# A change to a kernel

A Trainium2 kernel in Tile. Each change is traced through the code before it is run; then its result is given, and at the end why.

## The inputs

From the reference program:

~~~python
D_MODEL = 1024
BATCH = 1
SEQ = 256
DEPTH = 2
HEAD_DIM = 64
ROPE_THETA = 10000.0
GRID_W = 64
Q_BLOCK = 128
EPS = 1e-6
NEG_INF = -1e30
DA_HEADS = 4
GQ_HEADS = 8
GQ_KV = 2
DIL_GROUPS = ((128, 1), (512, 4), (2048, 16))
DIL_HEADS = 8
WIN_BLOCK = 64
NA_HEADS = 8
NA_ROWS = 8
NA_COLS = 16
NA_QC = 16
NA_KC_BLK = NA_QC + NA_COLS
N_BRANCH = 4
BRANCH_W = 512
D_FF = 2816
CONV_W = 3
A_QK = DA_HEADS * 2 * HEAD_DIM
A_V = DA_HEADS * 2 * HEAD_DIM
B_Q = GQ_HEADS * HEAD_DIM
B_KV = GQ_KV * HEAD_DIM
C_QKV = len(DIL_GROUPS) * DIL_HEADS * HEAD_DIM
D_QKV = NA_HEADS * HEAD_DIM
GATE_W = N_BRANCH * D_MODEL
PART_SIZES = (A_QK, A_QK, A_V, B_Q, B_KV, B_KV, C_QKV, C_QKV, C_QKV, D_QKV, D_QKV, D_QKV, GATE_W)
N_IN = sum(PART_SIZES)
kernel_name = 'hybrid_gated_mixer_encoder'
_drawn_inputs = setup_inputs
def setup_inputs(seed: int = 0) -> dict:
    key = jax.random.key(seed)
    ks = jax.random.split(key, 16)
    def nrm(k, shape, scale):
        return jax.random.normal(k, shape, jnp.float32) * scale
    return {
        'x': nrm(ks[0], (BATCH, SEQ, D_MODEL), 1.0),
        'norm1_g': 1.0 + nrm(ks[1], (DEPTH, D_MODEL), 0.02),
        'w_in': nrm(ks[2], (DEPTH, D_MODEL, N_IN), D_MODEL ** -0.5),
        'qk_g': 1.0 + nrm(ks[3], (DEPTH, N_BRANCH, 2, HEAD_DIM), 0.02),
        'lam': nrm(ks[4], (DEPTH, 4, HEAD_DIM), 0.1),
        'subln_g': 1.0 + nrm(ks[5], (DEPTH, 2 * HEAD_DIM), 0.02),
        'rpb': nrm(ks[6], (DEPTH, NA_HEADS, 2 * NA_ROWS - 1, 2 * NA_COLS - 1), 0.1),
        'w_branch': nrm(ks[7], (DEPTH, N_BRANCH, BRANCH_W, D_MODEL), BRANCH_W ** -0.5),
        'w_out': nrm(ks[8], (DEPTH, D_MODEL, D_MODEL), D_MODEL ** -0.5),
        'norm2_g': 1.0 + nrm(ks[9], (DEPTH, D_MODEL), 0.02),
        'w_up': nrm(ks[10], (DEPTH, D_MODEL, 2 * D_FF), D_MODEL ** -0.5),
        'conv_w': nrm(ks[11], (DEPTH, CONV_W, 2 * D_FF), CONV_W ** -0.5),
        'conv_b': nrm(ks[12], (DEPTH, 2 * D_FF), 0.02),
        'w_down': nrm(ks[13], (DEPTH, D_FF, D_MODEL), D_FF ** -0.5),
    }
def setup_inputs(seed=0):
    import zlib
    import numpy as np
    out = dict(_drawn_inputs(seed))
    spreads = {}
    factors = {'qk_g': 3.715, 'subln_g': 4.483, 'rpb': 4.034, 'norm2_g': 2.8, 'conv_b': 2.818}
    for name, (base, spread) in spreads.items():
        noise = np.random.default_rng([zlib.crc32(name.encode()), seed]).standard_normal(out[name].shape)
        drawn = base * np.exp(spread * noise) if base else spread * noise
        out[name] = jnp.asarray(drawn.astype(out[name].dtype))
    for name, factor in factors.items():
        out[name] = (out[name] * factor).astype(out[name].dtype)
    return out
~~~

## The kernel

This version passes the check below.

~~~python
import math
from contextlib import ExitStack
import numpy as np
import concourse.bass as bass
import concourse.tile as tile
from concourse import mybir
from concourse.masks import make_identity
F32 = mybir.dt.float32
F32R = mybir.dt.float32r
AF = mybir.ActivationFunctionType
ALU = mybir.AluOpType
AX = mybir.AxisListType
DM = 1024
S = 256
DEPTH = 2
HD = 64
DFF = 2816
N_IN = 12544
EPS = 1e-6
BIG = 1e30
AQ, AK, AV, BQ, BKV, CQ, CK, CV, DQ, DK, DV, GATES = (
    0, 512, 1024, 1536, 2048, 2304, 3840, 5376, 6912, 7424, 7936, 8448)
MA, MB, MC, MD = range(4)
LOAD_AHEAD = 3
def constants():
    i = np.arange(256)
    tok = 64 * (i % 4) + 4 * (i // 4 % 16) + i // 64
    tile_tok = tok.reshape(2, 128).T
    def angles(pos, dim):
        inv = np.float32(10000.0) ** (-(np.arange(0, dim, 2, dtype=np.float32) / np.float32(dim)))
        return (pos.astype(np.float32)[..., None] * inv.astype(np.float32)).astype(np.float32)
    def half_split(a):
        c, s = np.cos(a), np.sin(a)
        return np.concatenate([c, c], -1), np.concatenate([-s, s], -1)
    rope = np.zeros((128, 2, 2, 2, 64), np.float32)
    rope[:, 0, 0], rope[:, 0, 1] = half_split(angles(tile_tok, 64))
    cr, sr = half_split(angles(tile_tok // 64, 32))
    cc, sc = half_split(angles(tile_tok % 64, 32))
    rope[:, 1, 0] = np.concatenate([cr, cc], -1)
    rope[:, 1, 1] = np.concatenate([sr, sc], -1)
    p = np.arange(128)
    cb = 2 * np.arange(2)[None] + p[:, None] // 64
    c = 16 * cb + p[:, None] // 4 % 4 * 4 + p[:, None] // 16 % 4
    kc = np.clip(16 * cb - 8, 0, 32)[..., None] + np.arange(32)
    start = np.clip(c - 8, 0, 48)[..., None]
    maskd = np.where((kc >= start) & (kc < start + 16), 0.0, BIG).astype(np.float32)
    maskc = np.zeros((128, 2, 384), np.float32)
    cls = p // 4 % 4
    same = np.where(cls[:, None] == cls[None, :64], 0.0, BIG)
    for a in range(2):
        maskc[:, a, :256] = np.where(np.abs(tile_tok[:, a][:, None] - tok[None]) <= 64, 0.0, BIG)
        maskc[:64, a, 320:] = same[:64]
        maskc[64:, a, 256:320] = same[64:]
    perm = np.zeros((128, 128), np.float32)
    perm[64 * (p // 64) + 16 * (3 - p % 4) + 15 - (4 * (p // 4 % 4) + p // 16 % 4), p] = 1.0
    return np.concatenate([rope.reshape(128, -1), maskd.reshape(128, -1), perm], 1), maskc
def half(a, t):
    return a[..., t * 128:(t + 1) * 128]
def four(p):
    return p.rearrange("p (k n) -> p k n", k=4)
class Trunk:
    def __init__(self, tc, ctx, d):
        self.tc, self.nc, self.d = tc, tc.nc, d
        pool = lambda name, bufs, **kw: ctx.enter_context(tc.tile_pool(name=name, bufs=bufs, **kw))
        self.cp = pool("consts", 1)
        self.wp = pool("weights", 5)
        self.ap = pool("acts", 1)
        self.tp = pool("temps", 2)
        self.pp = pool("psum", 1, space=bass.MemoryType.PSUM)
        self.n = 0
        self.pairs = set()
        self.hold = {}
        self.late = set()
        self.jobs = []
        self.sched = {}
    def name(self, s):
        self.n += 1
        return f"{s}_{self.n}"
    def sb(self, pool, tag, shape, dt=F32, bufs=None):
        kw = {} if bufs is None else {"bufs": bufs}
        return pool.tile(shape, dt, tag=tag, name=self.name(tag), **kw)
    def t4(self, shape, dt=F32):
        return self.sb(self.ap, "t4", shape, dt, bufs=14)
    def ps(self, tag, shape=(128, 512)):
        bufs = {"mm": 4, "s": 1, "tp": 2, "o": 1}[tag]
        return self.pp.tile(list(shape), F32, tag=tag, name=self.name(tag), bufs=bufs)
    def small(self, tag, cols, bufs=4):
        return self.sb(self.tp, "sm_" + tag, [128, cols], F32, bufs=bufs)
    def setup(self):
        nc, d = self.nc, self.d
        self.x = self.cp.tile([128, 2, DM], F32, tag="x", name="x")
        self.ident = self.cp.tile([128, 128], F32, tag="ident", name="ident")
        make_identity(nc, self.ident)
        self.mhalf = self.cp.tile([128, 8], F32, tag="mhalf", name="mhalf")
        nc.gpsimd.memset(self.mhalf, -0.5)
        self.cst = self.cp.tile([128, 704], F32, tag="cst", name="cst")
        self.maskc = self.cp.tile([128, 2, 384], F32, tag="maskc", name="maskc")
        self.rope = self.cst[:, :512].rearrange("p (m c t d) -> p m c t d", m=2, c=2, t=2)
        self.maskd = self.cst[:, 512:576].rearrange("p (t k) -> p t k", t=2)
        self.perm = self.cst[:, 576:]
        self.hTh = self.cp.tile([128, 8, S], F32R, tag="hTh", name="hTh")
        self.hTl = self.cp.tile([128, 8, S], F32R, tag="hTl", name="hTl")
        self.tab = self.cp.tile([128, 3, 2, 2, 2, 64], F32, tag="tab", name="tab")
        self.dtab = self.cp.tile([128, 64], F32, tag="dtab", name="dtab")
        self.cwT = self.cp.tile([128, 4, 44], F32, tag="cwT", name="cwT")
    def late_setup(self):
        nc, d = self.nc, self.d
        nc.sync.dma_start(self.cst, d["cst"])
        nc.sync.dma_start(self.maskc, d["maskc"])
    def dram(self, name, offset, ap):
        t = self.d[name]
        return bass.AP(t.tensor, offset, ap)
    def rows(self, name, u, c0, n):
        return self.dram(name, u * DM + c0, [[4 * DM, 16], [64 * DM, 4], [1, n]])
    def load_g(self, l, which):
        g = self.sb(self.cp, "gbc", [128, DM], F32, bufs=1)
        self.nc.sync.dma_start(g, self.dram(which, l * DM, [[0, 128], [1, DM]]))
        return g
    def rsqrt_mean(self, dst, ss, n):
        nc = self.nc
        nc.gpsimd.tensor_scalar(dst, ss, EPS, None, op0=ALU.add)
        nc.gpsimd.tensor_tensor(dst, dst, self.mhalf[:, :n], ALU.pow)
    def prologue(self, l):
        nc = self.nc
        qkg = self.sb(self.cp, "qkg", [128, 4, 2, 64], F32, bufs=1)
        nc.sync.dma_start(qkg, self.dram("qk_g", l * 512, [[0, 128], [1, 512]]))
        lam = self.sb(self.cp, "lam", [128, 4, 64], F32, bufs=1)
        nc.sync.dma_start(lam, self.dram("lam", l * 256, [[0, 128], [1, 256]]))
        self.sg = self.sb(self.cp, "sg", [128, 1], F32, bufs=2)
        nc.sync.dma_start(self.sg, self.dram("subln_g", l * 128, [[1, 128], [1, 1]]))
        self.lambda_init = 0.8 - 0.6 * math.exp(-0.3 * l)
        for m in (MB, MA, MC):
            for k in range(2):
                f = 1.0
                if k == 0:
                    f = -0.125 if m == MC else 0.125
                g = qkg[:, m, k, :]
                for t in range(2):
                    nc.vector.scalar_tensor_tensor(
                        self.tab[:, m, k, 0, t, :], self.rope[:, m % 2, 0, t, :], f, g, op0=ALU.mult, op1=ALU.mult)
                    w = 16 if m == MB else 32
                    v = lambda a: a.rearrange("p (a b w) -> p a b w", b=2, w=w)
                    for b in range(2):
                        nc.vector.scalar_tensor_tensor(
                            v(self.tab[:, m, k, 1, t, :])[:, :, b, :], v(self.rope[:, m % 2, 1, t, :])[:, :, b, :], f,
                            v(g)[:, :, 1 - b, :], op0=ALU.mult, op1=ALU.mult)
        nc.vector.scalar_tensor_tensor(self.dtab, qkg[:, MD, 0, :], -0.125, qkg[:, MD, 1, :], op0=ALU.mult, op1=ALU.mult)
        pr = self.sb(self.tp, "lamp", [128, 2, 64], F32, bufs=1)
        lv = lam.rearrange("p (a b) d -> p a b d", b=2)
        nc.vector.tensor_tensor(pr, lv[:, :, 0, :], lv[:, :, 1, :], ALU.mult)
        s2 = self.small("lam", 2, 2)
        nc.vector.tensor_reduce(s2, pr, AX.X, ALU.add)
        nc.scalar.activation(s2, s2, AF.Exp)
        self.neglam = self.sb(self.cp, "neglam", [128, 1], F32, bufs=2)
        nc.vector.tensor_tensor(self.neglam, s2[:, 1:2], s2[:, 0:1], ALU.subtract)
        nc.vector.tensor_scalar(self.neglam, self.neglam, -self.lambda_init, None, op0=ALU.add)
        nc.vector.tensor_scalar(self.sg, self.sg, 1.0 - self.lambda_init, None, op0=ALU.mult)
    def bias_loads(self, l):
        self.braw = []
        for t in range(2):
            raw = self.t4([128, 8, 125])
            for s in range(2):
                cb = 2 * t + s
                off = l * 3720 + 124 + min(max(16 * cb - 8, 0), 32) - 16 * cb
                for r in range(4):
                    self.nc.sync.dma_start(raw[64 * s + 16 * r:64 * s + 16 * r + 16],
                                           self.dram("rpb", off + 31 * r, [[1, 16], [465, 8], [1, 125]]))
            self.braw.append(raw)
    def neigh_bias(self, slots=None):
        self.G = self.sb(self.ap, "G", [128, 4096], F32, bufs=1)
        self.dbias = self.G[:, :2048].rearrange("p (t h k) -> p t h k", t=2, h=8)
        for i in range(4):
            t, h = i // 2, 4 * (i % 2)
            p = self.ps(("s", "tp", "tp", "o")[i])
            self.nc.tensor.matmul(p[:, :500], self.perm, self.braw[t][:, h:h + 4, :], start=True, stop=True)
            if slots is None:
                self.bias_out(p, t, h)
            else:
                self.at(slots + i, 2, lambda p=p, t=t, h=h: self.bias_out(p, t, h, (self.last_split,)))
    def bias_out(self, p, t, h, after=None):
        base, mb = p[:], self.maskd[:, t, :]
        mk = bass.AP(mb.tensor, mb.offset, [mb.ap[0], (0, 4), (4, 8), (1, 4)])
        for j in range(4):
            rows = bass.AP(base.tensor, base.offset + 125 * j, [base.ap[0], (31, 4), (4, 8), (1, 4)])
            out = self.dbias[:, t, h + j, :].rearrange("p (u c r) -> p r c u", u=4, c=8)
            with self.behind(after):
                self.nc.vector.tensor_tensor(out, mk, rows, ALU.subtract)
    def conv_params(self, l):
        nc = self.nc
        raw = self.t4([44, 4, 128])
        nc.sync.dma_start(raw[:, 0:3, :], self.dram("conv_w", l * 3 * 2 * DFF, [[128, 44], [2 * DFF, 3], [1, 128]]))
        nc.sync.dma_start(raw[:, 3, :], self.dram("conv_b", l * 2 * DFF, [[128, 44], [1, 128]]))
        self.cwraw = raw
    def conv_transpose(self):
        p = self.ps("tp")
        for j in range(4):
            self.nc.tensor.transpose(p[:, j * 44:(j + 1) * 44], self.cwraw[:, j, :], self.ident[:44, :44])
        self.nc.vector.tensor_copy(self.cwT, p[:, :176].rearrange("p (j c) -> p j c", j=4))
    def add_jobs(self, *jobs):
        self.jobs.extend(jobs)
    def load(self, j):
        if j >= len(self.jobs):
            return
        job = self.jobs[j]
        job["w"] = self.sb(self.wp, "w", [128, 2048], F32, bufs=3)
        for dst, src in job["src"](job["w"][:]):
            self.nc.sync.dma_start(dst, src)
    def split(self, i):
        j, c = divmod(i, 2)
        if j >= len(self.jobs):
            return
        job = self.jobs[j]
        hi = self.sb(self.wp, "hi", [128, 1024], F32R, bufs=5)
        lo = self.sb(self.wp, "lo", [128, 1024], F32R, bufs=5)
        w = job["w"][:, c * 1024:(c + 1) * 1024]
        self.nc.scalar.copy(hi, w)
        self.last_split = self.nc.vector.tensor_tensor(lo, w, hi[:].bitcast(F32), ALU.subtract).ins
        job.setdefault("hl", []).append((hi, lo))
    def at(self, j, q, fn):
        self.sched.setdefault((j, q), []).append(fn)
    def fat(self, s, fn):
        j = math.floor(s)
        self.at(j, int((s - j) * 4), fn)
    def run(self):
        for j in range(1, LOAD_AHEAD):
            self.load(j)
        for i in range(3):
            self.split(i)
        for j, job in enumerate(self.jobs):
            first, second = j in self.pairs, j - 1 in self.pairs
            self.load(j + LOAD_AHEAD)
            if not second:
                self.split(2 * j + 3)
            for fn in self.sched.get((j, -1), []):
                fn()
            for q in range(4):
                src, sq = job, q
                if first:
                    src, sq = self.jobs[j + q // 2], q % 2
                elif second:
                    src, sq = self.jobs[j - 1 + q // 2], 2 + q % 2
                src["mm"](src["hl"], sq)
                if q == 1 and j not in self.late:
                    with self.behind(self.hold.get((j, 0))):
                        self.split(2 * j + (3 if second else 4))
                for fn in self.sched.get((j, q), []):
                    fn()
            if second:
                with self.behind(self.hold.get((j, 1))):
                    if j in self.late:
                        self.split(2 * j + 3)
                    self.split(2 * j + 4)
    def behind(self, last):
        stack = ExitStack()
        for i in last or ():
            stack.enter_context(self.tc.issue_after(i))
        return stack
    def mm3(self, out, xh, xl, wh, wl, first, last, stationary_w=False):
        mm = self.nc.tensor.matmul
        if stationary_w:
            mm(out, wh, xh, start=first, stop=False)
            mm(out, wl, xh, start=False, stop=False)
            mm(out, wh, xl, start=False, stop=last)
        else:
            mm(out, xh, wh, start=first, stop=False)
            mm(out, xh, wl, start=False, stop=False)
            mm(out, xl, wh, start=False, stop=last)
    def tok_block(self, src, xs, kt0, nkt, tot, out, cols, tile_major=False, local=False):
        steps = [(k, t) for k in range(nkt) for t in range(2)]
        if tile_major:
            steps = [(k, t) for t in range(2) for k in range(nkt)]
        per = len(steps) // 4
        nh = nkt // 2
        def mm(hl, q):
            xh, xl = xs()
            o = out()
            hv, lv = ([hl[h][i].rearrange("p (k n) -> p k n", k=nh) for h in range(len(hl))] for i in range(2))
            todo = steps[q * per:(q + 1) * per]
            if tile_major and isinstance(o[1], tuple) and q >= 2:
                todo = [(k, 1) for k in range(nkt)]
            for k, t in todo:
                kt = kt0 + k
                kx = k if local else kt
                h, lo = hv[k // nh], lv[k // nh]
                parts = [(o[t], 0, cols)] if not isinstance(o[t], tuple) else [(o[t][i], i * cols // 2, cols // 2) for i in range(2)]
                if tile_major and len(parts) == 2:
                    parts = [parts[q - 2]]
                for p, c0, cn in parts:
                    self.mm3(p[:, :cn], half(xh[:, kx, :], t), half(xl[:, kx, :], t), h[:, k % nh, c0:c0 + cn], lo[:, k % nh, c0:c0 + cn], kt == 0, kt == tot - 1)
        return {"src": src, "mm": mm}
    def wsrc(self, name, base, ld, row0, nkt, col0, cols):
        def src(w):
            return [(w.rearrange("p (k n) -> p k n", k=nkt),
                     self.dram(name, base + row0 * ld + col0, [[ld, 128], [128 * ld, nkt], [1, cols]]))]
        return src
    def in_block(self, l, col0, tile_major=False):
        cell = {}
        def out():
            if "o" not in cell:
                cell["o"] = [self.ps("mm"), self.ps("mm")]
            return cell["o"]
        xs = lambda: (self.hTh, self.hTl)
        for h in range(2):
            self.add_jobs(self.tok_block(self.wsrc("w_in", l * DM * N_IN, N_IN, h * 512, 4, col0, 512),
                                         xs, h * 4, 4, 8, out, 512, tile_major=tile_major))
        return cell
    def norm_vec(self, t, g, ss, n):
        nc = self.nc
        rs = self.small("nr", 1)
        nc.vector.tensor_scalar(rs, ss[:, 0:1], ss[:, 1:2], EPS, op0=ALU.add, op1=ALU.add)
        if n == 3:
            nc.vector.tensor_tensor(rs, rs, ss[:, 2:3], ALU.add)
        nc.gpsimd.tensor_tensor(rs, rs, self.mhalf[:, :1], ALU.pow)
        xn = self.t4([128, DM])
        for i in range(2):
            s = slice(i * 512, (i + 1) * 512)
            nc.vector.scalar_tensor_tensor(xn[:, s], self.x[:, t, s], rs[:, 0:1], g[i] if isinstance(g, list) else g[:, s], op0=ALU.mult, op1=ALU.mult)
        return xn
    def norm_tr(self, t, xn, by_token=False):
        for i in range(2):
            p = self.ps("mm")
            for k in range(4):
                self.nc.tensor.transpose(p[:, k * 128:(k + 1) * 128], xn[:, i * 512 + k * 128:i * 512 + (k + 1) * 128], self.ident)
            hl = [a[:, i * 4:i * 4 + 4, :] for a in (self.hTh, self.hTl)]
            if not by_token:
                last = self.evac_split([(four(p), *(half(a, t) for a in hl))])
                continue
            pv = p.rearrange("p (k u c r) -> p u k c r", k=4, u=2, c=16)
            tv = [a.rearrange("p k (r c u) -> p u k c r", r=4, c=16) for a in hl]
            last = self.evac_split([(pv[:, u], tv[0][:, 2 * t + u], tv[1][:, 2 * t + u]) for u in range(2)])
        return last
    def evac_split(self, parts, scale=None):
        nc = self.nc
        for p, h, lo in parts:
            i0 = nc.scalar.copy(h, p) if scale is None else nc.scalar.activation(h, p, AF.Copy, scale=scale)
        for p, h, lo in parts:
            if scale is None:
                i1 = nc.vector.tensor_tensor(lo, p, h.bitcast(F32), ALU.subtract)
            else:
                i1 = nc.vector.scalar_tensor_tensor(lo, p, scale, h.bitcast(F32), op0=ALU.mult, op1=ALU.subtract)
        return i0.ins, i1.ins
    def sumsq(self, t, cols, ss, i):
        junk = self.sb(self.tp, "sq", [128, 512], F32, bufs=1)
        self.nc.scalar.activation(junk[:, :cols.stop - cols.start], self.x[:, t, cols], AF.Square, scale=1.0 / 32.0,
                                  accum_out=ss[:, i:i + 1])
    def qk_vec(self, p, t, m, k, nh, res):
        nc = self.nc
        w = nh * 64
        sq = self.sb(self.tp, "sq", [128, 512], F32, bufs=1)
        nc.scalar.activation(sq[:, :w], p[:, :w], AF.Square, scale=0.125)
        rs = self.small("qr", 8)
        hv = lambda a: a.rearrange("p (h d) -> p h d", d=64)
        nc.vector.tensor_reduce(rs[:, :nh], hv(sq[:, :w]), AX.X, ALU.add)
        self.rsqrt_mean(rs[:, :nh], rs[:, :nh], nh)
        qn = self.sb(self.tp, "qn", [128, 512], F32, bufs=3)
        nc.vector.tensor_tensor(hv(qn[:, :w]), hv(p[:, :w]), rs[:, :nh].unsqueeze(2).to_broadcast([128, nh, 64]), ALU.mult)
        if m == MD:
            if k == 1:
                nc.vector.tensor_tensor(hv(qn[:, :w]), hv(qn[:, :w]),
                                        self.dtab.unsqueeze(1).to_broadcast([128, nh, 64]), ALU.mult)
        else:
            t2 = self.sb(self.tp, "t2", [128, 512], F32, bufs=1)
            hw = 16 if m == MB else 32
            rv = lambda a: a.rearrange("p (h b w) -> p h b w", b=2, w=hw)
            tv = lambda a: a.rearrange("p (a b w) -> p a b w", b=2, w=hw)
            na = 64 // (2 * hw)
            for a in range(na):
                for b in range(2):
                    o = t2[:, :w].rearrange("p (h a b w) -> p h a b w", a=na, b=2, w=hw)[:, :, a, b, :]
                    i = qn[:, :w].rearrange("p (h a b w) -> p h a b w", a=na, b=2, w=hw)[:, :, a, 1 - b, :]
                    sv = tv(self.tab[:, m, k, 1, t, :])[:, a, b, :]
                    nc.vector.tensor_tensor(o, i, sv.unsqueeze(1).to_broadcast([128, nh, hw]), ALU.mult)
            nc.vector.tensor_tensor(hv(qn[:, :w]), hv(qn[:, :w]),
                                    self.tab[:, m, k, 0, t, :].unsqueeze(1).to_broadcast([128, nh, 64]), ALU.mult)
            nc.vector.tensor_tensor(qn[:, :w], qn[:, :w], t2[:, :w], ALU.add)
        res[t] = qn
    def qk_transpose(self, res, t, dst, m, k):
        nc = self.nc
        qn = res[t]
        p = self.ps("tp")
        if m == MB and k == 1:
            dup = self.sb(self.tp, "t2", [128, 512], F32, bufs=1)
            src = qn[:, :128].rearrange("p (g d) -> p g d", g=2).unsqueeze(2).to_broadcast([128, 2, 2, 64])
            nc.vector.tensor_copy(dup[:, :256].rearrange("p (g r d) -> p g r d", g=2, r=2), src)
            for i in range(2):
                nc.tensor.transpose(p[:, i * 128:(i + 1) * 128], dup[:, i * 128:(i + 1) * 128], self.ident)
            nc.scalar.copy(dst[:, :2, t * 128:(t + 1) * 128], p[:, :256].rearrange("p (k n) -> p k n", k=2))
            return
        for i in range(4):
            nc.tensor.transpose(p[:, i * 128:(i + 1) * 128], qn[:, i * 128:(i + 1) * 128], self.ident)
        if m == MD and k == 0:
            src = p.rearrange("p (k u c j) -> p u k c j", k=4, u=2, c=4)
            out = dst.rearrange("p k (c u j) -> p u k c j", c=4, u=4)
            for u in range(2):
                nc.scalar.copy(out[:, 2 * t + u], src[:, u])
            return
        nc.scalar.copy(dst[:, :, t * 128:(t + 1) * 128], p.rearrange("p (k n) -> p k n", k=4))
    def unit(self, u):
        return {"S": lambda: self.score(u), "T": lambda: self.transp(u), "V": lambda: self.pv(u)}
    def score(self, u):
        nc = self.nc
        m, t = u["m"], u["t"]
        st = u["st"]
        p = self.ps("s")
        e = self.sb(self.tp, "e", [128, 512], F32, bufs=3)
        u["e"] = e
        if "sums" not in st:
            st["sums"] = {}
        if t not in st["sums"]:
            st["sums"][t] = self.small("sums", 8)
        sums = st["sums"][t]
        ts_ = slice(t * 128, (t + 1) * 128)
        if m == MC:
            h = u["h"]
            pr, r = h // 2, slice(64 * (h % 2), 64 * (h % 2) + 64)
            nc.tensor.matmul(p[:, :256], st["qT"][0][r, pr, ts_], st["kT"][0][r, pr, :], start=True, stop=True)
            for b in range(2):
                bs = slice(t * 128 + 64 * b, t * 128 + 64 * b + 64)
                for g in (1, 2):
                    c0 = 256 + 64 * ((g - 1) if b == 0 else (2 - g))
                    nc.tensor.matmul(p[64 * b:64 * b + 64, c0:c0 + 64], st["qT"][g][r, pr, bs], st["kT"][g][r, pr, bs], start=True, stop=True)
            mn = self.small("mn", 4)
            nc.vector.tensor_tensor_reduce(e[:, :384], p[:, :384], self.maskc[:, t, :], 1.0, 3e38, ALU.add, ALU.min, mn[:, 0:1])
            nc.scalar.activation(e[:, :384], e[:, :384], AF.Exp, scale=-1.0, bias=mn[:, 0:1], accum_out=sums[:, h:h + 1])
            return
        if m == MD:
            mn = self.small("mn", 4)
            heads = [2 * i + u["k"] for i in range(4)]
            r = slice(64 * u["k"], 64 * u["k"] + 64)
            for i, h in enumerate(heads):
                kv = st["kT"][0][r, h // 2, :].rearrange("p (u x) -> p u x", u=4)
                for s in range(2):
                    cb = 2 * t + s
                    c0 = min(max(16 * cb - 8, 0), 32)
                    nc.tensor.matmul(p[64 * s:64 * s + 64, i * 128:(i + 1) * 128], st["qT"][0][r, h // 2, 64 * cb:64 * cb + 64],
                                     kv[:, :, c0:c0 + 32], start=True, stop=True)
            for i, h in enumerate(heads):
                s = slice(i * 128, (i + 1) * 128)
                nc.vector.tensor_tensor_reduce(e[:, s], p[:, s], self.dbias[:, t, h, :], 1.0, 3e38, ALU.add, ALU.min, mn[:, i:i + 1])
                nc.scalar.activation(e[:, s], e[:, s], AF.Exp, scale=-1.0, bias=mn[:, i:i + 1], accum_out=sums[:, h:h + 1])
            return
        k = u["k"]
        h0 = 4 * (k // 2) + k % 2
        heads = (h0, h0 + 2)
        r = slice(64 * (h0 % 2), 64 * (h0 % 2) + 64)
        for i, h in enumerate(heads):
            kp = h // 4 if m == MB else h // 2
            nc.tensor.matmul(p[:, i * 256:(i + 1) * 256], st["qT"][0][r, h // 2, ts_], st["kT"][0][r, kp, :], start=True, stop=True)
        mn = self.small("mn", 4)
        nc.vector.tensor_reduce(mn[:, :2], p.rearrange("p (c k) -> p c k", c=2), AX.X, ALU.max, negate=True)
        for i, h in enumerate(heads):
            s = slice(i * 256, (i + 1) * 256)
            nc.scalar.activation(e[:, s], p[:, s], AF.Exp, bias=mn[:, i:i + 1], accum_out=sums[:, h:h + 1])
        if m == MA and k % 2 == 1:
            cf = self.small("cf", 4)
            sv = sums[:, h0 - 1:h0 + 3].rearrange("p (h c) -> p h c", c=2)
            nc.vector.reciprocal(cf[:, 0:2], sv[:, :, 1])
            nc.vector.scalar_tensor_tensor(cf[:, 2:4], sv[:, :, 0], self.neglam_l[u["l"]][:, 0:1], cf[:, 0:2], op0=ALU.mult, op1=ALU.mult)
            e0 = st["prev"]
            for i in range(2):
                s = slice(i * 256, (i + 1) * 256)
                nc.vector.scalar_tensor_tensor(e[:, s], e[:, s], cf[:, 2 + i:3 + i], e0[:, s], op0=ALU.mult, op1=ALU.add)
        st["prev"] = e
    def transp(self, u):
        nc = self.nc
        if u["m"] == MA and u["k"] % 2 == 0:
            return
        n = 3 if u["m"] == MC else 4
        p = self.ps("tp")
        e = u["e"]
        for i in range(n):
            nc.tensor.transpose(p[:, i * 128:(i + 1) * 128], e[:, i * 128:(i + 1) * 128], self.ident)
        pt = self.sb(self.tp, "pt", [128, 512], F32, bufs=2)
        nc.vector.tensor_copy(pt[:, :n * 128], p[:, :n * 128])
        u["pt"] = pt
    def pv(self, u):
        nc = self.nc
        if u["m"] == MA and u["k"] % 2 == 0:
            return
        m, t, st, pt = u["m"], u["t"], u["st"], u["pt"]
        o = st.setdefault("o", {})
        if t not in o:
            o[t] = self.ps("o")
        o = o[t]
        v = st["v"]
        blk = lambda i: pt[:, i * 128:(i + 1) * 128]
        if m == MC:
            h = u["h"]
            s = slice(h * 64, (h + 1) * 64)
            for i in range(2):
                nc.tensor.matmul(o[:, s], blk(i), v[0][:, i, s], start=i == 0, stop=False)
            for b in range(2):
                nc.tensor.matmul(o[64 * b:64 * b + 64, s], blk(2)[:, 64 * b:64 * b + 64], v[1 + b][:, t, s], start=False, stop=True)
        elif m == MD:
            for i in range(4):
                h = 2 * i + u["k"]
                hs = slice(h * 64, (h + 1) * 64)
                for s in range(2):
                    nc.tensor.matmul(o[64 * s:64 * s + 64, hs], blk(i)[:, 64 * s:64 * s + 64], v[1 + t][:, s, hs], start=True, stop=True)
        elif m == MA:
            for c in range(2):
                h = u["k"] - 1 + c
                s = slice(h * 128, (h + 1) * 128)
                for i in range(2):
                    nc.tensor.matmul(o[:, s], blk(2 * c + i), v[0][:, i, s], start=i == 0, stop=i == 1)
        else:
            for c in range(2):
                h = 4 * (u["k"] // 2) + u["k"] % 2 + 2 * c
                s = slice(h * 64, (h + 1) * 64)
                vs = slice((h // 4) * 64, (h // 4) * 64 + 64) if m == MB else s
                for i in range(2):
                    nc.tensor.matmul(o[:, s], blk(2 * c + i), v[0][:, i, vs], start=i == 0, stop=i == 1)
        if u["last"]:
            self.finish(u, o)
    def finish(self, u, o):
        nc = self.nc
        m, t, st = u["m"], u["t"], u["st"]
        sums = st["sums"][t]
        nh = 4 if m == MA else 8
        d = 512 // nh
        hv = lambda a: a.rearrange("p (h d) -> p h d", d=d)
        if "osb" not in st:
            st["osb"] = self.t4([128, 2, 512])
        osb = st["osb"]
        r = self.small("rcp", 8)
        if m == MA:
            nc.vector.reciprocal(r[:, :4], sums.rearrange("p (h c) -> p h c", c=2)[:, :, 0])
            sq = self.sb(self.tp, "sq", [128, 512], F32, bufs=1)
            nc.vector.tensor_tensor(hv(osb[:, t, :]), hv(o[:]), r[:, :4].unsqueeze(2).to_broadcast([128, 4, 128]), ALU.mult)
            nc.scalar.activation(sq, osb[:, t, :], AF.Square, scale=1.0 / math.sqrt(128.0))
            rr = self.small("rr", 4)
            nc.vector.tensor_reduce(rr, hv(sq[:]), AX.X, ALU.add)
            self.rsqrt_mean(rr[:, :4], rr[:, :4], 4)
            nc.vector.tensor_tensor(hv(osb[:, t, :]), hv(osb[:, t, :]), rr.unsqueeze(2).to_broadcast([128, 4, 128]), ALU.mult)
        else:
            nc.vector.reciprocal(r, sums)
            nc.vector.tensor_tensor(hv(osb[:, t, :]), hv(o[:]), r.unsqueeze(2).to_broadcast([128, 8, 64]), ALU.mult)
    def o_transpose(self, st, m, t):
        nc = self.nc
        if "oTh" not in st:
            st["oTh"] = self.t4([128, 4, S], F32R)
            st["oTl"] = self.t4([128, 4, S], F32R)
        p = self.ps("tp")
        for i in range(4):
            nc.tensor.transpose(p[:, i * 128:(i + 1) * 128], st["osb"][:, t, i * 128:(i + 1) * 128], self.ident)
        oh, ol = st["oTh"][:], st["oTl"][:]
        if m == MD:
            pv = p.rearrange("p (k s u j) -> p s k u j", k=4, s=2, u=4)
            v = lambda a: a.rearrange("p k (u t s j) -> p t s k u j", u=4, t=2, s=2)[:, t]
            self.evac_split([(pv[:, s], v(oh)[:, s], v(ol)[:, s]) for s in range(2)])
        else:
            self.evac_split([(four(p), half(oh, t), half(ol, t))], scale=st["scale"][:, 0:1] if m == MA else None)
    def layer(self, l):
        nc = self.nc
        base = len(self.jobs)
        J = lambda s: base + s
        if not hasattr(self, "neglam_l"):
            self.neglam_l, self.sg_l = {}, {}
        def start():
            if l == 0:
                self.late_setup()
                self.bias_loads(0)
            self.prologue(l)
            if l == 0:
                self.neigh_bias()
            self.neglam_l[l] = self.neglam
            self.sg_l[l] = self.sg
        stt = [{"qT": [], "kT": [], "v": []} for _ in range(4)]
        slot = [0]
        def qk(m, k, col0, tile_major=False):
            cell = self.in_block(l, col0, tile_major)
            slot[0] += 2
            e = slot[0] - 1
            res = {}
            c2 = {}
            def vec(t):
                self.qk_vec(cell["o"][t], t, m, k, 8, res)
            def tr(t):
                if "d" not in c2:
                    c2["d"] = self.t4([128, 4, S])
                    stt[m]["kT" if k else "qT"].append(c2["d"])
                self.qk_transpose(res, t, c2["d"], m, k)
            self.at(J(e), 3, lambda: vec(0))
            self.at(J(e), 3, lambda: vec(1))
            self.at(J(e + 2), 0, lambda: tr(0))
            self.at(J(e + 2), 2, lambda: tr(1))
        def vblock(m, col0, g=0):
            cell = self.in_block(l, col0)
            slot[0] += 2
            e = slot[0] - 1
            def ev():
                v = stt[m]["v"]
                if g == 0:
                    v.append(self.t4([128, 2, 512]))
                elif g == 1:
                    v.extend([self.t4([128, 2, 512]), self.t4([128, 2, 512])])
                for t in range(2):
                    o = cell["o"][t]
                    if g == 0:
                        nc.scalar.copy(v[0][:, t, :], o)
                        continue
                    for b in range(2):
                        r = slice(64 * b, 64 * b + 64)
                        w = r if g == 1 else slice(64 - 64 * b, 128 - 64 * b)
                        nc.scalar.copy(v[1 + b][w, t, :], o[r])
            def windows():
                v = stt[MD]["v"]
                for i in range(2):
                    v.append(self.t4([128, 2, 512]))
                for cb in range(4):
                    c0 = min(max(16 * cb - 8, 0), 32)
                    for u in range(4):
                        nc.sync.dma_start(v[1 + cb // 2][32 * u:32 * u + 32, cb % 2, :],
                                          v[0][64 * (u % 2) + c0:64 * (u % 2) + c0 + 32, u // 2, :])
            self.at(J(e), 3, ev)
            if m == MD:
                self.at(J(e + 1), 1, windows)
        def bkv():
            cell = {}
            def out():
                if "o" not in cell:
                    cell["o"] = [self.ps("mm"), self.ps("mm")]
                return cell["o"]
            self.add_jobs(self.tok_block(self.wsrc("w_in", l * DM * N_IN, N_IN, 0, 8, BKV, 256),
                                         lambda: (self.hTh, self.hTl), 0, 8, 8, out, 256))
            slot[0] += 1
            e = slot[0] - 1
            res, c2 = {}, {}
            def vec():
                v = self.t4([128, 2, 128])
                stt[MB]["v"].append(v)
                for t in range(2):
                    self.qk_vec(cell["o"][t], t, MB, 1, 2, res)
                    nc.scalar.copy(v[:, t, :], cell["o"][t][:, 128:256])
            def tr(t):
                if "d" not in c2:
                    c2["d"] = self.t4([128, 2, S])
                    stt[MB]["kT"].append(c2["d"])
                self.qk_transpose(res, t, c2["d"], MB, 1)
            self.at(J(e), 3, vec)
            self.at(J(e + 2), 0, lambda: tr(0))
            self.at(J(e + 2), 2, lambda: tr(1))
        def gate(i, c, first):
            cell = self.in_block(l, GATES + i * DM + c * 512)
            slot[0] += 2
            e = slot[0] - 1
            def ev():
                if first and c == 0:
                    self.G = self.sb(self.ap, "G", [128, 4096], F32, bufs=1)
                for t in range(2):
                    nc.scalar.activation(self.gslice(c, t), cell["o"][t], AF.Tanh, scale=0.5)
            self.at(J(e), 3, ev)
        def branch(i, c, first):
            cell = {}
            def out():
                if "o" not in cell:
                    cell["o"] = [self.ps("mm"), self.ps("mm")]
                return cell["o"]
            xs = lambda: (stt[i]["oTh"], stt[i]["oTl"])
            self.add_jobs(self.tok_block(self.wsrc("w_branch", (l * 4 + i) * 512 * DM, DM, 0, 4, c * 512, 512),
                                         xs, 0, 4, 4, out, 512))
            slot[0] += 1
            e = slot[0] - 1
            def ev():
                for t in range(2):
                    g, mg = self.gslice(c, t), self.mslice(c, t)
                    if first:
                        nc.vector.scalar_tensor_tensor(mg, g, 1.0, cell["o"][t], op0=ALU.add, op1=ALU.mult)
                    else:
                        nc.vector.scalar_tensor_tensor(g, g, 1.0, cell["o"][t], op0=ALU.add, op1=ALU.mult)
                        nc.vector.tensor_tensor(mg, mg, g, ALU.add)
            self.at(J(e), 3, ev)
        def units(m, s0, step=1):
            n = {MA: 4, MB: 4, MC: 8, MD: 2}[m]
            i = 0
            for t in range(2):
                for k in range(n):
                    u = {"m": m, "t": t, "st": stt[m], "l": l, "last": k == n - 1, ("h" if m == MC else "k"): k}
                    s = s0 + i * step
                    self.fat(J(s), lambda u=u: self.score(u))
                    self.fat(J(s + 1.25), lambda u=u: self.transp(u))
                    self.fat(J(s + 2), lambda u=u: self.pv(u))
                    i += 1
        def scale_a():
            stt[MA]["scale"] = self.sg_l[l]
        self.pairs.add(J(0))
        qk(MD, 0, DQ, tile_major=True)
        qk(MD, 1, DK)
        vblock(MD, DV)
        qk(MB, 0, BQ)
        bkv()
        qk(MA, 0, AQ)
        qk(MA, 1, AK)
        vblock(MA, AV)
        for g in range(3):
            qk(MC, 0, CQ + g * 512)
            qk(MC, 1, CK + g * 512)
        for g in range(3):
            vblock(MC, CV + g * 512, g)
        if l + 1 < DEPTH:
            self.at(J(54), -1, lambda: self.bias_loads(l + 1))
        self.at(J(0), -1, start)
        self.at(J(20), -1, scale_a)
        units(MD, 6)
        units(MB, 14)
        units(MA, 22)
        units(MC, 31, 0.9)
        for n, i in enumerate((MD, MB, MA, MC)):
            if i != MC:
                for c in range(2):
                    gate(i, c, n == 0)
                for t in range(2):
                    self.at(J(slot[0] - 2), t, lambda i=i, t=t: self.o_transpose(stt[i], i, t))
                for c in range(2):
                    branch(i, c, n == 0)
            else:
                for c in range(2):
                    gate(i, c, n == 0)
                    if c == 0:
                        for t in range(2):
                            self.at(J(slot[0] - 1), t, lambda i=i, t=t: self.o_transpose(stt[i], i, t))
                    branch(i, c, n == 0)
        ns = slot[0]
        mt = {}
        def merged_t(i, t):
            if i not in mt:
                mt[i] = (self.t4([128, 4, S], F32R), self.t4([128, 4, S], F32R))
            p = self.ps("tp")
            for k in range(4):
                nc.tensor.transpose(p[:, k * 128:(k + 1) * 128], self.mslice(i, t)[:, k * 128:(k + 1) * 128], self.ident)
            self.evac_split([(four(p), half(mt[i][0][:], t), half(mt[i][1][:], t))], scale=0.5)
        for t in range(2):
            self.at(J(ns - 3), 1 + t, lambda t=t: merged_t(0, t))
            self.at(J(ns), t, lambda t=t: merged_t(1, t))
        acc = {}
        def wout_out(c):
            def out():
                if c not in acc:
                    acc[c] = [self.ps("mm"), self.ps("mm")]
                    if c == 1:
                        acc[c][1] = (acc[c][1], self.ps("o"))
                return acc[c]
            return out
        for kh in range(2):
            for c in range(2):
                self.add_jobs(self.tok_block(self.wsrc("w_out", l * DM * DM, DM, kh * 512, 4, c * 512, 512),
                                             lambda kh=kh: mt[kh], kh * 4, 4, 8, wout_out(c), 512,
                                             tile_major=(kh == 1), local=True))
        sst = {}
        def resid(t, cols, src, i):
            if t not in sst:
                sst[t] = self.small("ss", 4)
            xs = self.x[:, t, cols]
            nc.vector.tensor_tensor(xs, xs, src, ALU.add)
            self.sumsq(t, cols, sst[t], i)
        def out_c0(t):
            resid(t, slice(0, 512), acc[0][t], 0)
        def pre_norm2():
            self.g2 = self.load_g(l, "norm2_g")
            self.conv_params(l)
        def out_c1(t, h):
            if t == 0 and h == 1:
                resid(0, slice(512, 1024), acc[1][0], 1)
            elif t == 1:
                resid(1, slice(512 + h * 256, 768 + h * 256), acc[1][1][h][:, :256], 1 + h)
            if h == 1:
                last = self.norm_tr(t, self.norm_vec(t, self.g2, sst[t], 2 + t), by_token=True)
                self.hold[J(ns + 3), t] = last
                if t == 1:
                    if l + 1 < DEPTH:
                        self.neigh_bias(J(ns + 5))
        self.at(J(40), -1, pre_norm2)
        self.at(J(ns + 1), 3, self.conv_transpose)
        self.pairs.add(J(ns + 2))
        self.late.add(J(ns + 3))
        self.at(J(ns + 2), 1, lambda: out_c0(0))
        self.at(J(ns + 2), 3, lambda: out_c1(0, 1))
        self.at(J(ns + 3), 1, lambda: out_c0(1))
        self.at(J(ns + 3), 2, lambda: out_c1(1, 0))
        self.at(J(ns + 3), 3, lambda: out_c1(1, 1))
        slot[0] += 4
        gh = {}
        def up(c):
            cell = {}
            def src(w):
                wv = w.rearrange("p (z k n) -> p z k n", z=2, k=8)
                b0 = l * DM * 2 * DFF
                return [(wv[:, z], self.dram("w_up", b0 + z * DFF + c * 128, [[2 * DFF, 128], [128 * 2 * DFF, 8], [1, 128]]))
                        for z in range(2)]
            def mm(hl, q):
                if "o" not in cell:
                    cell["o"] = self.ps("mm")
                o = cell["o"]
                z = q // 2
                hv, lv = (a.rearrange("p (k n) -> p k n", k=8) for a in hl[z])
                for k in range(4 * (q % 2), 4 * (q % 2) + 4):
                    self.mm3(o[:, z * 256:(z + 1) * 256], self.hTh[:, k, :], self.hTl[:, k, :], hv[:, k, :], lv[:, k, :],
                             k == 0, k == 7, stationary_w=True)
            def post():
                o = cell["o"]
                y = self.sb(self.tp, "e", [128, 512], F32, bufs=3)
                cw = lambda j, z: self.cwT[:, j, z * 22 + c:z * 22 + c + 1]
                for z in range(2):
                    b = z * 256
                    nc.scalar.activation(y[:, b:b + 256], o[:, b:b + 256], AF.Identity, scale=cw(1, z), bias=cw(3, z))
                    nc.vector.scalar_tensor_tensor(y[:, b + 1:b + 256], o[:, b:b + 255], cw(0, z), y[:, b + 1:b + 256],
                                                   op0=ALU.mult, op1=ALU.add)
                    nc.vector.scalar_tensor_tensor(y[:, b:b + 255], o[:, b + 1:b + 256], cw(2, z), y[:, b:b + 255],
                                                   op0=ALU.mult, op1=ALU.add)
                s = self.sb(self.tp, "pt", [128, 512], F32, bufs=2)
                nc.scalar.activation(s[:, :256], y[:, :256], AF.Silu)
                nc.vector.tensor_tensor(s[:, 256:], s[:, :256], y[:, 256:], ALU.mult)
                if c % 4 == 0:
                    gh[c // 4] = (self.t4([128, 4, S], F32R), self.t4([128, 4, S], F32R))
                h, lo = (a[:, c % 4, :].rearrange("p (u c r) -> p r c u", u=4, c=16) for a in gh[c // 4])
                g = s[:, 256:].rearrange("p (r c u) -> p r c u", r=4, c=16)
                nc.scalar.copy(h, g)
                nc.vector.tensor_tensor(lo, g, h.bitcast(F32), ALU.subtract)
            self.add_jobs({"src": src, "mm": mm})
            slot[0] += 1
            self.at(J(slot[0] - 1), 3, post)
        for c in range(22):
            up(c)
        dacc = []
        def down(i):
            def mm(hl, q):
                if not dacc:
                    dacc.extend([self.ps("s"), self.ps("tp"), self.ps("tp"), self.ps("o")])
                steps = [(k, t) for k in range(2) for t in range(2)]
                pairs = [(steps[q][0], steps[q][1], c) for c in range(2)]
                if i == 9:
                    pairs = [(q % 2, q // 2, c) for c in range(2)]
                if i == 10:
                    pairs = [(k, q // 2, q % 2) for k in range(2)]
                for k, t, c in pairs:
                    kt = 2 * i + k
                    g, gl = gh[kt // 4]
                    sl = slice(t * 128, (t + 1) * 128)
                    cs = slice(c * 512, (c + 1) * 512)
                    self.mm3(dacc[2 * t + c][:, :], g[:, kt % 4, sl], gl[:, kt % 4, sl], hl[k][0][:, cs], hl[k][1][:, cs], kt == 0, kt == 21)
            self.add_jobs({"src": self.wsrc("w_down", l * DFF * DM, DM, i * 256, 2, 0, 1024), "mm": mm})
            slot[0] += 1
        for i in range(11):
            down(i)
        e = slot[0] - 1
        sst2 = {}
        def fin(t, c):
            cs = slice(c * 512, (c + 1) * 512)
            xs = self.x[:, t, cs]
            nc.vector.tensor_tensor(xs, xs, dacc[2 * t + c], ALU.add)
            if l + 1 == DEPTH:
                for u in (2 * t, 2 * t + 1):
                    (nc.sync, nc.scalar)[u % 2].dma_start(self.rows("out", u, c * 512, 512), self.x[64 * (u % 2):64 * (u % 2) + 64, t, cs])
                return
            if c == 0:
                sst2[t] = self.small("ss", 4)
            self.sumsq(t, cs, sst2[t], c)
            if c == 1:
                xn = self.norm_vec(t, self.g1, sst2[t], 2)
                if t == 0:
                    self.hold[J(e), 0] = self.norm_tr(0, xn)
                else:
                    self.at(J(e + 1), 0, lambda: self.norm_tr(1, xn))
        if l + 1 < DEPTH:
            def lg():
                self.g1 = self.load_g(l + 1, "norm1_g")
            self.at(J(e - 12), -1, lg)
        self.pairs.add(J(e - 1))
        for t in range(2):
            for c in range(2):
                self.at(J(e - 1 + t), 2 + c, lambda t=t, c=c: fin(t, c))
    def gslice(self, c, t):
        o = 2048 + c * 1024 + t * 512
        return self.G[:, o:o + 512]
    def mslice(self, c, t):
        o = c * 1024 + t * 512
        return self.G[:, o:o + 512]
    def first_norm(self):
        nc, d = self.nc, self.d
        warm = self.small("warm", 1, 1)
        nc.scalar.activation(warm, self.mhalf[:, :1], AF.Exp)
        job = self.jobs[0]
        job["w"] = self.sb(self.wp, "w", [128, 2048], F32, bufs=3)
        (dst, src), = job["src"](job["w"][:])
        for t in range(2):
            for u in (2 * t, 2 * t + 1):
                nc.sync.dma_start(self.x[64 * (u % 2):64 * (u % 2) + 64, t, :], self.rows("x", u, 0, DM))
            nc.sync.dma_start(dst[:, 2 * t:2 * t + 2], bass.AP(src.tensor, src.offset + t * 256 * N_IN, [src.ap[0], (src.ap[1][0], 2), src.ap[2]]))
            if t == 0:
                row = self.t4([1, DM])
                nc.scalar.dma_start(row, self.dram("norm1_g", 0, [[DM, 1], [1, DM]]))
        ones = self.small("ones", 128, 1)[:1]
        nc.gpsimd.memset(ones, 1.0)
        g = [self.ps("mm") for i in range(2)]
        for i in range(2):
            nc.tensor.matmul(g[i], ones, row[:, i * 512:(i + 1) * 512], start=True, stop=True)
        for t in range(2):
            ss = self.small("ss", 4)
            for i in range(2):
                self.sumsq(t, slice(i * 512, (i + 1) * 512), ss, i)
            xn = self.norm_vec(t, g, ss, 2)
            if t == 0:
                self.norm_tr(0, xn)
            else:
                self.at(0, 0, lambda: self.norm_tr(1, xn))
def trunk_kernel(tc, d):
    with ExitStack() as ctx:
        k = Trunk(tc, ctx, d)
        for l in range(DEPTH):
            k.layer(l)
        k.setup()
        k.first_norm()
        k.run()
_INS = ["x", "norm1_g", "w_in", "qk_g", "lam", "subln_g", "rpb", "w_branch", "w_out", "norm2_g", "w_up", "conv_w", "conv_b", "w_down"]
def build(shapes):
    import concourse.bacc as _bacc
    nc = _bacc.Bacc("TRN2", target_bir_lowering=False, num_devices=1)
    d = {n: nc.dram_tensor(f"in_{n}_dram", s, mybir.dt.float32, kind="ExternalInput").ap() for n, s in shapes.items()}
    d["out"] = nc.dram_tensor("out_0_dram", (1, S, DM), mybir.dt.float32, kind="ExternalOutput").ap()
    with tile.TileContext(nc, schedule_with_timeline_sim=True) as tc:
        trunk_kernel(tc, d)
    return nc
def kernel(**inputs):
    from concourse.bass_utils import run_bass_kernel_spmd as _run
    arrays = {n: np.ascontiguousarray(inputs[n]) for n in _INS}
    arrays["cst"], arrays["maskc"] = constants()
    nc = build({n: a.shape for n, a in arrays.items()})
    r = _run(nc, [{f"in_{n}_dram": a for n, a in arrays.items()}], core_ids=[0])
    return r.results[0]["out_0_dram"]
~~~

## The check

Each version is built for the chip and then run in the instruction-level simulator with its race detector on. The run must end, and the outputs must be finite and agree with the reference within bounds. A version can fail by a data race, a semaphore race, a deadlock, NaN or inf, wrong values, a read of memory that it has not written, or a refusal by the build. The simulator fills memory that was never written with NaN and refuses most reads of bytes that still belong to an earlier tile. Tile gives a tile its slot at its first write; tiles of one tag take their slots in the order in which the code first writes them, while other ready work may be reordered; a deadlock over slots is found when the kernel is built.

## Change 1, to the kernel above

~~~diff
--- before.py
+++ after.py
@@ -683,6 +683,21 @@
                     i += 1
         def scale_a():
             stt[MA]["scale"] = self.sg_l[l]
+        def mix(i, first=False):
+            if i != MC:
+                for c in range(2):
+                    gate(i, c, first)
+                for t in range(2):
+                    self.at(J(slot[0] - 2), t, lambda i=i, t=t: self.o_transpose(stt[i], i, t))
+                for c in range(2):
+                    branch(i, c, first)
+                return
+            for c in range(2):
+                gate(i, c, first)
+                if c == 0:
+                    for t in range(2):
+                        self.at(J(slot[0] - 1), t, lambda i=i, t=t: self.o_transpose(stt[i], i, t))
+                branch(i, c, first)
         self.pairs.add(J(0))
         qk(MD, 0, DQ, tile_major=True)
         qk(MD, 1, DK)
@@ -692,34 +707,23 @@
         qk(MA, 0, AQ)
         qk(MA, 1, AK)
         vblock(MA, AV)
+        mix(MD, True)
         for g in range(3):
             qk(MC, 0, CQ + g * 512)
             qk(MC, 1, CK + g * 512)
         for g in range(3):
             vblock(MC, CV + g * 512, g)
+        mix(MB)
+        mix(MA)
+        mix(MC)
         if l + 1 < DEPTH:
             self.at(J(54), -1, lambda: self.bias_loads(l + 1))
         self.at(J(0), -1, start)
         self.at(J(20), -1, scale_a)
         units(MD, 6)
-        units(MB, 14)
-        units(MA, 22)
-        units(MC, 31, 0.9)
-        for n, i in enumerate((MD, MB, MA, MC)):
-            if i != MC:
-                for c in range(2):
-                    gate(i, c, n == 0)
-                for t in range(2):
-                    self.at(J(slot[0] - 2), t, lambda i=i, t=t: self.o_transpose(stt[i], i, t))
-                for c in range(2):
-                    branch(i, c, n == 0)
-            else:
-                for c in range(2):
-                    gate(i, c, n == 0)
-                    if c == 0:
-                        for t in range(2):
-                            self.at(J(slot[0] - 1), t, lambda i=i, t=t: self.o_transpose(stt[i], i, t))
-                    branch(i, c, n == 0)
+        units(MB, 11)
+        units(MA, 18, 1.25)
+        units(MC, 37, 0.85)
         ns = slot[0]
         mt = {}
         def merged_t(i, t):
~~~

### Trace

**Step 1. The diff by hunk.**
- Hunk 1 adds the local function `mix(i, first=False)`. It holds the old gate, o_transpose and branch body, with `first` in place of `n == 0`. It touches `slot[0]`, tag "t4" (`oTh`/`oTl`), tag "G", and PSUM tags "mm" and "tp".
- Hunk 2 calls `mix(MD, True)` after `vblock(MA, AV)`, and `mix(MB)`, `mix(MA)`, `mix(MC)` after the MC V blocks. The old loop goes. Units start at MD 6, MB 11, MA 18 (step 1.25) and MC 37 (step 0.85). Lifetimes in "t4", "e", "pt", "sums", "o" and "G" move.

**Step 2. Job numbers.** MD takes 0-5, MB q 6-7, bkv 8, MA q 9-10, MA k 11-12, MA v 13-14. `mix(MD)` takes gates 15-18 and branches 19 and 20; `J(slot[0] - 2)` is evaluated at slot 19, so its transposes sit at J(17). MC q/k take 21-32 and MC V 33-38. `mix(MB)` takes 39-44 with transposes at J(41). `mix(MA)` takes 45-50 with transposes at J(47). `mix(MC)` takes gate 51-52, branch 53, gate 54-55, branch 56, with transposes at J(52). Hence `ns` is 57. The old order sums to 57 as well, so the fixed hooks `J(40)`, `J(54)` and `ns`-relative ones keep their places.

**Step 3. Do the scores find their operands written?** `tr` runs at e+2.
- MD is unchanged.
- MB q has e=7, so qT is written at J(9). bkv has e=8: v at J(8),3 and kT at J(10),0 and J(10),2. The first MB score is J(11),0, after both.
- MA q is written at J(12), MA k at J(14), MA v at J(14),3. The first MA score is J(18).
- MC tiles are written at J(24), 26, 28, 30, 32 and 34, and the first score is J(37). V group 0 is written at J(34),3, group 1 at J(36),3 and group 2 at J(38),3. The first `pv` is 37+2 = J(39),0, one quarter after group 2. `score` reads no V, so the tight case closes.

**Step 4. Do the o_transposes and branches follow their producers?** The MD units' last pv is at 9+2 = 11 and its transpose at 17. MB has 8 units, score 11..18, last pv 20, transpose 41. MA has s = 18+1.25i up to 26.75, last pv 28.75, transpose 47. MC has 16 units, s up to 37+12.75 = 49.75, last pv 51.75, transpose J(52),0. A rounding of 0.85·15 moves that pv by at most a quarter, still within J(51). `scale_a` at J(20) precedes its use at J(47). Branches at 19, 43, 49 and 53 all come after their transposes.

**Step 5. PSUM "o" with one buffer: can two accumulators overlap?** MB t=1 opens at pv 17 and finishes at 20. MA's first real pv is unit 1, at 19.25+2 = 21.25, because even k returns early. MA t=0 finishes at 23.75; t=1 opens at 26.25 and finishes at 28.75. MC t=0 runs 39 to 44.95, and t=1 opens at 45.8. Every `finish` is emitted before the next opening write, so a slot is always freed by earlier code.

**Step 6. "e" (3) and "pt" (2) where MB meets MA.** The score order is MB6 at 17, MB7 at 18, MA0 at 18 (MB is registered first), MA1 at 19.25. MA1 takes MB6's slot, whose transpose was at 18.25. MA2 at 20.5 takes MB7's, read at 19.25. MA3 at 21.75 takes MA0's, whose last read is `st["prev"]` inside MA1. MA4 at 23 takes MA1's, transposed at 20.5. In MC, score i+3 comes 2.55 after score i, while transp i comes 1.25 after. For "pt", transp i+2 is at +2.95, past pv i at +2, more than one quarter apart. No slot is asked for before its reader is emitted.

**Step 7. "t4" has 14 slots: is a fifteenth ever needed?** From J(36),3 to the last MC score the six MC q/k tiles and three V tiles are live, which makes 9.
- J(17): MD osb, two MD oT, three MB operands, three MA operands and MB osb (opened at 16). That is 10.
- J(26): three MA operands, MB osb, MA osb and two MC tiles. That is 7.
- J(40): 9, plus MB osb, MA osb and the conv raw tile. That is 12.
- J(41): two MB oT make 14. MB osb is released after J(41),1, leaving 13.
- J(44),3: MC osb opens at 44.95, making 14. The branch matmuls of J(44) are already emitted, so the two oT then go, leaving 12.
- J(47): two MA oT make 14. MA osb then goes.
- J(52): q/k and V are finished; MC osb, raw and two MC oT remain.
- J(54): raw, MC oT 2, `bias_loads` 2 and mt0 2 make 7.

The peak is exactly 14, three times, and each allocation needs only releases whose reads come earlier in the code. First writes also come in this order, so no wait cycle forms.

**Step 8. "G" with one buffer.** `dbias` is the first 2048 columns of the tile from `neigh_bias`; its last reads are the MD scores, at J(9). The new G is made in `ev` of the first gate, `if first and c == 0`, at J(16),3. `first` is True for MD only, so one G serves the layer. Could `mslice`, aliasing `dbias` columns, clobber it? It is a new tile that waits for the old one's release, and those reads do not depend on it. Next-layer `neigh_bias` comes at J(60), after `merged_t` at J(54) and J(57).

**Step 9. Values.** MD writes `mg` with `(g+1)*psum` at J(19),3 and J(20),3. MB, MA and MC accumulate into it, in the old order. MB's first gate overwrites `gslice` at J(40),3, after MD's read; Tile adds that wait. `mix` binds `i` by default argument, so its lambdas hold the right branch.

**Step 10. Remaining rotations.** "sums" has 4 slots in the same allocation order: MA t=1 at 23 needs MD's t=1 slot, finished at 11. "qn" (3) keeps its MB/bkv/MA pattern; MC pairs are transposed at e+2 quarters 0 and 2, before the next `vec` at quarter 3. "mm" gives gates two banks, read at J(e),3 by Tanh. Each "tp" tile is evacuated in the function that fills it. No new operand form or tile size appears, and the removed loop carried no explicit wait.

**Step 11. Weighing.** No fault was found. The riskiest place is the "t4" peak of exactly 14 at J(41), J(44) and J(47); `bufs=14` covers it, with all freeing reads emitted earlier. Next is the first MC `pv` at J(39),0, closed by V group 2 written at J(38),3. The forecast is that this version passes, with slot pressure the remaining doubt.

Verdict before the run: it passes the check (chance of passing: 90 in 100).

### Result

The version passed the check.

## Why change 1 passed

A near version read memory that it had not written, or went out of bounds:

~~~text
RuntimeError: Attempt to read data for sbuf tensor t4_171_932 (id: 150) accessed memory that's partially uninitialized
~~~

From that version to this one:

~~~diff
--- before.py
+++ after.py
@@ -722,5 +722,5 @@
         self.at(J(20), -1, scale_a)
         units(MD, 6)
-        units(MB, 10)
+        units(MB, 11)
         units(MA, 18, 1.25)
         units(MC, 37, 0.85)
~~~

The margin that decided is that of MB's K tile. `bkv` is job 8, so its hooks put `tr(0)` at `J(10)`, quarter 0, and `tr(1)` at `J(10)`, quarter 2. Each writes only `dst[:, :2, t * 128:(t + 1) * 128]`, that is 128 of the 256 token columns. A score reads all 256 through `st["kT"][0][r, kp, :]`. `units(MB, 11)` puts the first score at `J(11)`, quarter 0, after both halves are written.

In the near version `units(MB, 10)` puts it at `J(10)`, quarter 0. There `tr(0)` was registered earlier and runs first, but `tr(1)` comes two quarters later. The matmul is therefore written in the code with columns 128 to 255 still unwritten. Tile orders a read behind writes already traced, so nothing makes it wait for a later one. The message reports a "t4" tensor "partially uninitialized", and kT comes from `self.t4([128, 2, S])`. Counting the calls of `name` in the order in which the code makes them, from `first_norm` into `run`, gives number 171 to the tile that `tr(0)` of `bkv` makes at `J(10)` in layer 0, so `t4_171_932` is kT. The start slot is the only difference between the two versions.

The deciding rules are the code's hook order and the check's refusal of never-written bytes, which the message shows. The original kernel had `units(MB, 14)`, four jobs after `J(10)`.

On a chip. No chip run of this version is shown, and a pass in the simulator leaves that open.

The trace in hindsight. The forecast was right. Step 3 decided it: "kT at J(10),0 and J(10),2. The first MB score is J(11),0, after both." That is exactly the margin the near version lost, though step 11 ranked the t4 peak and the first MC `pv` as riskier.

Step 10 is false in "Each "tp" tile is evacuated in the function that fills it": `neigh_bias` fills "tp" tiles that `bias_out` reads, for the next layer from later hooks, and `down` fills two that `fin` reads. The outcome does not turn on this. The other recounts hold, including the t4 peak of 14 at J(41), J(44) and J(47). The pass settles the slot-pressure doubt for the build and the simulator.

To carry over. When a consumer is moved earlier in a hook schedule, compare its job and quarter with the last of the partial writes that fill its operand, since Tile cannot order a read behind a write that the code has not yet reached.
